# A change to a kernel

A Trainium2 kernel in raw Bass. Each change is traced through the code before it is run; then its result is given, and at the end why.

## The inputs

From the reference program:

~~~python
D_MODEL = 1024
BATCH = 1
SEQ = 256
DEPTH = 1
DEC_BATCH = 8
DEC_SEQ = 8
PAST_LEN = 2048
PAGE_SIZE = 128
N_MEM = 256
D_A = D_MODEL // 2
CONV_A = 3
D_B = D_MODEL // 2
CONV_B = 31
N_XHEADS = 4
XHEAD_DIM = D_MODEL // 8
D_X = N_XHEADS * XHEAD_DIM
N_BRANCH = 3
D_IN = 3 * D_A + 2 * D_B + D_X + N_BRANCH * D_MODEL
N_EXPERTS = 32
TOP_K = 4
D_FF = D_MODEL
SWIGLU_LIMIT = 7.0
SWIGLU_ALPHA = 1.702
MOE_BLOCK = 128
EPS = 1e-5
kernel_name = 'hybrid_gatedconv_conformer_memxattn_moe_step'
_drawn_inputs = setup_inputs
def setup_inputs(seed: int = 0) -> dict:
    key = jax.random.key(seed)
    ks = jax.random.split(key, 40)
    D = D_MODEL
    L = DEPTH
    def nrm(k, shape, scale):
        return scale * jax.random.normal(k, shape, jnp.float32)
    return {
        'x_prompt': nrm(ks[0], (BATCH, SEQ, D), 1.0),
        'x_sample': nrm(ks[1], (DEC_BATCH, DEC_SEQ, D), 1.0),
        'mem_prompt': nrm(ks[2], (BATCH, N_MEM, D), 1.0),
        'state_conv_a': nrm(ks[3], (L, DEC_BATCH, CONV_A - 1, D_A), 1.0),
        'state_conv_b': nrm(ks[4], (L, DEC_BATCH, CONV_B - 1, D_B), 0.5),
        'cache_mem_k': nrm(ks[5], (L, DEC_BATCH, N_MEM, N_XHEADS, XHEAD_DIM), 1.0),
        'cache_mem_v': nrm(ks[6], (L, DEC_BATCH, N_MEM, N_XHEADS, XHEAD_DIM), 1.0),
        'norm_mix': 1.0 + nrm(ks[7], (L, D), 0.02),
        'w_in': nrm(ks[8], (L, D, D_IN), D ** -0.5),
        'w_conv_a': nrm(ks[9], (L, CONV_A, D_A), CONV_A ** -0.5),
        'w_out_a': nrm(ks[10], (L, D_A, D), D_A ** -0.5),
        'w_conv_b': nrm(ks[11], (L, CONV_B, D_B), CONV_B ** -0.5),
        'b_conv_b': nrm(ks[12], (L, D_B), 0.02),
        'ln_conv_b_g': 1.0 + nrm(ks[13], (L, D_B), 0.02),
        'ln_conv_b_b': nrm(ks[14], (L, D_B), 0.02),
        'w_out_b': nrm(ks[15], (L, D_B, D), D_B ** -0.5),
        'norm_mem': 1.0 + nrm(ks[16], (L, D), 0.02),
        'w_mem_kv': nrm(ks[17], (L, D, 2 * D_X), D ** -0.5),
        'w_out_x': nrm(ks[18], (L, D_X, D), D_X ** -0.5),
        'w_o': nrm(ks[19], (L, D, D), D ** -0.5),
        'norm_ffn': 1.0 + nrm(ks[20], (L, D), 0.02),
        'w_router': nrm(ks[21], (L, D, N_EXPERTS), D ** -0.5),
        'b_router': nrm(ks[22], (L, N_EXPERTS), 0.01),
        'w_gu': nrm(ks[23], (L, N_EXPERTS, D, 2 * D_FF), D ** -0.5),
        'b_gu': nrm(ks[24], (L, N_EXPERTS, 2 * D_FF), 0.01),
        'w_dn': nrm(ks[25], (L, N_EXPERTS, D_FF, D), D_FF ** -0.5),
        'b_dn': nrm(ks[26], (L, N_EXPERTS, D), 0.01),
        'norm_final': 1.0 + nrm(ks[27], (D,), 0.02),
    }
def setup_inputs(seed=0):
    import zlib
    import numpy as np
    out = dict(_drawn_inputs(seed))
    spreads = {}
    factors = {'ln_conv_b_b': 2.735,
     'norm_mem': 2.854,
     'b_router': 3.011,
     'b_gu': 8.0,
     'b_dn': 8.0,
     'norm_final': 9.64,
     'ln_conv_b_g': 2.717}
    for name, (base, spread) in spreads.items():
        noise = np.random.default_rng([zlib.crc32(name.encode()), seed]).standard_normal(out[name].shape)
        drawn = base * np.exp(spread * noise) if base else spread * noise
        out[name] = __import__('jax').numpy.asarray(drawn.astype(out[name].dtype))
    for name, factor in factors.items():
        out[name] = (out[name] * factor).astype(out[name].dtype)
    return out
~~~

## The kernel

This version passes the check below. Parts that the changes do not touch are left out, as marked.

~~~python
import concourse.bass as bass
from concourse import mybir
from contextlib import ExitStack
F32 = mybir.dt.float32
I32 = mybir.dt.int32
U32 = mybir.dt.uint32
ALU = mybir.AluOpType
ACT = mybir.ActivationFunctionType
AX = mybir.AxisListType
P = 128
D = 1024
KT = D // P
SEQ = 256
NS, LS = 8, 8
T = SEQ + NS * LS
TT = 3
ROWS = [P, P, T - 2 * P]
# ... lines 18 to 20 left out
HEADS, HD = 4, 128
MEM = 256
NE, TOPK = 32, 4
EPS = 1e-5
LIMIT, ALPHA = 7.0, 1.702
SLOTS = 6
# ... lines 27 to 34 stand in the diff
EXTB = PADB + SEQ + NS * (PADB + LS)
CHUNKS = ["val", "gate", "c", "h", "k", "v", "q", "b",
          "gA0", "oA", "s0", "gA1", "s1",
          "gB0", "oB", "s2", "gB1", "s3",
# ... lines 39 to 43 left out
STREAM = [(0, c) for c in range(4)]
# ... lines 45 to 47 left out
AT = {ec: m for m, ec in enumerate(STREAM)}
# ... lines 49 to 69 left out
def program(nc, a, o, ctx):
    def sb(name, shape, dt=F32):
        return ctx.enter_context(nc.sbuf_tensor(name, shape, dt))
    def sem(name):
        return ctx.enter_context(nc.semaphore(name))
    ring = sb("ring", [P, SLOTS, 4096])
    X = sb("X", [P, TT, D])
    XN = sb("XN", [P, TT, D])
    arena = sb("arena", [P, 19872])
    PS = ctx.enter_context(nc.psum_tensor("PS", [P, 8, 512], F32))
    def view(at, *dims):
        n = 1
        for d in dims:
            n *= d
        v = arena[:, at:at + n]
        names = "abcdef"[:len(dims)]
        if len(dims) > 1:
            v = v.rearrange(f"p ({' '.join(names)}) -> p {' '.join(names)}",
                            **{names[i]: dims[i] for i in range(1, len(dims))})
        return v
# ... lines 90 to 98 left out
    merged = view(10208, KT, T)
# ... lines 100 to 121 left out
    L = view(9216, TT, NE)
    top = view(9312, TT, 8)
    idxf = view(9336, TT, 8)
    idxu = view(9360, TT, 8).bitcast(U32)
    M = view(9384, TT, NE)
    R = view(9480, TT, NE)
    EX = view(9576, TT, NE)
# ... lines 129 to 136 stand in the diff
    maxi = view(9858, 2).bitcast(I32)
    gsel = view(9860, TT, TOPK)
# ... lines 139 to 154 stand in the diff
    Zs = view(16352, 2, 512)
    bias = view(17376, D)
    nffnB = view(18400, D)
    normfin = view(18400, D)
    final = XN
    ident = sb("ident", [P, P])
    ones = sb("ones", [P, P])
    onesC = sb("onesC", [P, P])
# ... lines 163 to 170 stand in the diff
    wr = sb("wr", [P, KT, NE])
    br = sb("br", [1, NE])
    ss = sb("ss", [P, 8])
    rstd = sb("rstd", [P, 8])
    eps = sb("eps", [P, 1])
    mx = sb("mx", [P, 12, 2])
    sm = sb("sm", [P, 12, 2])
    WB, WA, BB, LG, LB = 0, CB, CB + CA, CB + CA + 1, CB + CA + 2
# ... lines 179 to 188 left out
    outs, consts = sem("outs"), sem("consts")
# ... lines 190 to 195 left out
    dve_chain, act_chain = sem("dve_chain"), sem("act_chain")
    convb_done, conva_done = sem("convb_done"), sem("conva_done")
    mean_done, centred, squared, var_done, ln_std, ln_scaled, branchB = (
        sem(s) for s in ("mean_done", "centred", "squared", "var_done", "ln_std", "ln_scaled", "branchB"))
# ... lines 200 to 213 stand in the diff
    yr_in = [sem(f"yr_in{i}") for i in range(TOPK)]
# ... lines 215 to 230 stand in the diff
    wgu = a["w_gu"][0].rearrange("e (p k) n -> e p k n", p=P)
# ... lines 232 to 236 left out
    def slot(n, k):
        return ring[:, slot_of(n), :].rearrange("p (k n) -> p k n", k=k)
    def moe_ring(m, k):
        s = moe_slot(m)
        v = ring[:, s, :] if s < SLOTS else ring_low[:, s - SLOTS, :]
        return v.rearrange("p (k n) -> p k n", k=k)
# ... lines 243 to 254 stand in the diff
        sp.dma_start(X[:, 0:2, :], x_p).then_inc(x_in, 16)
        sp.dma_start(X[0:ROWS[2], 2, :], x_s).then_inc(x_in, 16)
        def mixer_chunk(n):
# ... lines 258 to 273 left out
            else:
                t = 4 * int(name[2])
# ... lines 276 to 282 stand in the diff
            mixer_chunk(n)
# ... lines 284 to 316 left out
        for w in range(1, WINDOWS):
            with sp.If(most > WIN * w):
# ... lines 319 to 327 left out
                for m in range(RING):
                    expert_chunk(m).then_inc(over_back, 16)
                sp.nop()
            sp.nop()
        for m in range(RING, NCH):
# ... lines 333 to 338 stand in the diff
                .then_inc(yr_in[r], 16)
            sp.dma_start(yr(r)[0:ROWS[2], 2, :], y_rows[r * T + 2 * P:(r + 1) * T, :]).then_inc(yr_in[r], 16)
# ... lines 341 to 345 left out
    def _(pool):
# ... lines 347 to 352 left out
        nc.gpsimd.affine_select(out=ident[:], in_=ident[:], compare_op=ALU.not_equal, fill=1.0, base=0,
                                pattern=[[-1, P]], channel_multiplier=1).then_inc(consts, 1)
        nc.gpsimd.affine_select(out=before[:], in_=before[:], compare_op=ALU.is_gt, fill=0.0, base=0,
# ... lines 356 to 371 stand in the diff
            nc.gpsimd.tensor_tensor(dst_p, dst_p, t[:, 0:SEQ], ALU.mult)
            nc.gpsimd.tensor_tensor(dst_s, dst_s, t[:, SEQ:T].rearrange("p (s l) -> p s l", s=NS), ALU.mult) \
# ... lines 374 to 381 left out
        nc.gpsimd.tensor_copy(newA[:].rearrange("p c (s r) -> p c s r", s=NS), zA()[:, :, :, LS:]).then_inc(so_packed, 1)
# ... lines 383 to 417 stand in the diff
            scatter(sems, v, NE - 1)
        pool.wait_ge(h_out, 32)
        pool.wait_ge(cnt_ready, 1)
# ... lines 421 to 431 stand in the diff
        act.dma_start(memx[:], a["mem_prompt"][0].rearrange("(t p) d -> p t d", p=P)).then_inc(mem_in, 16)
# ... lines 433 to 446 left out
        def link(ins):
            chain[0] += 1
            ins.then_inc(act_chain, 1)
            act.wait_ge(act_chain, chain[0])
        act.wait_ge(x_in, 32)
        act.wait_ge(consts, 1)
        for tt in range(TT):
            link(nc.scalar.activation(junk[0:ROWS[tt], :], X[0:ROWS[tt], tt, :], ACT.Square,
                                      accum_out=ss[0:ROWS[tt], tt:tt + 1]))
# ... lines 456 to 458 left out
        for c0, c1, rows in ((0, 2, P), (2, 3, ROWS[2]), (3, 5, P)):
            nc.scalar.activation(ss[0:rows, c0:c1], ss[0:rows, c0:c1], ACT.Sqrt, bias=eps[0:rows, :],
                                 scale=1.0 / D).then_inc(ffn_sq, 1)
# ... lines 462 to 498 left out
        for i, (dst, n) in enumerate(((outB[:, 0], 4 * PADB), (outB[:, 1], 4 * PADB), (outBp, PADB),
                                      (outA, NS * PADA), (outAp, PADA))):
# ... lines 501 to 527 left out
        for ct in range(CT):
            nc.scalar.activation(convB[:, ct, :], convB[:, ct, :], ACT.Silu, bias=CW[:, ct, LB:LB + 1],
                                 scale=CW[:, ct, LG:LG + 1]).then_inc(branchB, 1)
# ... lines 531 to 562 left out
        act.wait_ge(merged_ready, 16)
        act.wait_ge(y_done, 24)
# ... lines 565 to 596 stand in the diff
                                 ACT.Copy).then_inc(sems["xT_ready"], 1)
        def move_out(sems, v, e):
            act.wait_ge(sems["dn_done"], NE * v + e + 1)
            if NE * v + e:
                act.wait_ge(sems["scattered"], 32 * (NE * v + e))
            nc.scalar.activation(Zs[:], PS[:, 4:6, :], ACT.Copy).then_inc(sems["zs_ready"], 1)
        def window(sems, v):
            move_tokens(sems, v, 0)
            for e in range(NE):
# ... lines 606 to 611 left out
                act.wait_ge(sems["ta_done"], NE * v + e + 1)
# ... lines 613 to 636 stand in the diff
                                      ACT.Square, accum_out=ss[0:ROWS[tt], tt:tt + 1]))
        for c0, c1, rows in ((0, 2, P), (2, 3, ROWS[2])):
            nc.scalar.activation(ss[0:rows, c0:c1], ss[0:rows, c0:c1], ACT.Sqrt, bias=eps[0:rows, :],
                                 scale=1.0 / D).then_inc(ffn_sq, 1)
    @block.vector
    def _(dve):
        chain = [0]
        def tick(ins):
            chain[0] += 1
            ins.then_inc(dve_chain, 1)
# ... lines 647 to 652 stand in the diff
        for tt in range(TT):
            nc.vector.tensor_scalar(XN[0:ROWS[tt], tt, :], X[0:ROWS[tt], tt, :], rstd[0:ROWS[tt], tt:tt + 1], None,
                                    ALU.mult).then_inc(x_normed, 1)
# ... lines 656 to 678 left out
        def conv(width, ext, zs, out, w0, pad, ct, bias_col, done):
            prev = None
            out_s = out[:, ct, SEQ:T].rearrange("p (s l) -> p s l", s=NS)
            for t in range(width):
                wt = CW[:, ct, w0 + t:w0 + t + 1]
                for dst, src in ((out[:, ct, 0:SEQ], ext[:, ct, t:t + SEQ]), (out_s, zs[:, :, t:t + LS])):
# ... lines 685 to 691 left out
                    else:
                        ins = nc.vector.scalar_tensor_tensor(dst, src, wt, dst, ALU.mult, ALU.add)
# ... lines 694 to 755 left out
        sample_out(NS - 1)
# ... lines 757 to 845 stand in the diff
# ... lines 846 to 848 left out
                    .then_inc(sems["gu_read"], 1)
                dve.wait_ge(sems["gu_read"], n)
                nc.vector.scalar_tensor_tensor(ubuf[:], ubuf[:], 1.0, gbuf[:], ALU.add, ALU.mult) \
                    .then_inc(sems["prod"], 1)
                dve.wait_ge(sems["prod"], n)
                dve.wait_ge(sems["sig_done"], n)
                nc.vector.tensor_tensor(ubuf[:], ubuf[:], sbuf[:], ALU.mult).then_inc(sems["act_ready"], 1)
        dve.wait_ge(cnt_ready, 1)
# ... lines 857 to 868 stand in the diff
                if r:
# ... lines 870 to 876 stand in the diff
        for tt in range(TT):
            r = ROWS[tt]
            nc.vector.scalar_tensor_tensor(final[0:r, tt, :], X[0:r, tt, :], rstd[0:r, tt:tt + 1], normfin[0:r, :],
                                           ALU.mult, ALU.mult).then_inc(fin_out, 1)
    @block.tensor
    def _(pe):
        mm = nc.tensor.matmul
        def tr(out, in_):
            n = in_.shape[0]
            return nc.tensor.transpose(out, in_, ident[0:n, 0:n])
# ... lines 887 to 917 left out
        def arrive(n):
            pe.wait_ge(loaded[slot_of(n)], arrived(n))
        def chunk(name):
            return CHUNKS.index(name)
# ... lines 922 to 963 left out
        for i, (src, n) in enumerate(zip(sources, (4 * PADB, 4 * PADB, PADB, NS * PADA, PADA))):
# ... lines 965 to 1077 left out
            gate_tile(g)
# ... lines 1079 to 1135 stand in the diff
                pe.wait_ge(sems["actT_ready"], NE * v + max(e - 1, 0))
            for k in range(KT):
                last = tr(PS[:, 6 + k // 4, (k % 4) * WIN:(k % 4 + 1) * WIN], XG[:, k * P:(k + 1) * P])
# ... lines 1139 to 1162 left out
            pe.wait_ge(sems["act_ready"], NE * v + e + 1)
# ... lines 1164 to 1168 left out
            last.then_inc(sems["ta_done"], 1)
# ... lines 1170 to 1181 left out
            last.then_inc(sems["dn_done"], 1)
# ... lines 1183 to 1196 left out
        def window(sems, v):
# ... lines 1198 to 1202 left out
                    pe.wait_ge(sems["gu_read"], n)
# ... lines 1204 to 1207 left out
                    pe.wait_ge(sems["actT_ready"], n)
                    if n > 1:
                        pe.wait_ge(sems["zs_ready"], n - 1)
                    either(e - 1, down, sems, v)
                turn_act(sems, v, e)
            pe.wait_ge(sems["actT_ready"], NE * (v + 1))
# ... lines 1214 to 1229 stand in the diff
        "norm_final"]
_OUTS = [("y_prompt", (1, SEQ, D)), ("y_sample", (NS, LS, D)), ("new_a_prompt", (1, 1, PADA, CH)),
         ("new_b_prompt", (1, 1, PADB, CH)), ("new_k", (1, 1, MEM, HEADS, HD)), ("new_v", (1, 1, MEM, HEADS, HD)),
         ("new_a_sample", (1, NS, PADA, CH)), ("new_b_sample", (1, NS, PADB, CH))]
def kernel(**inputs):
# ... lines 1235 to 1240 left out
    for name in _INS:
        x = _np.ascontiguousarray(inputs[name])
        arrays[f"in_{name}"] = x
        ins[name] = nc.dram_tensor(f"in_{name}", x.shape, _mybir.dt.from_np(x.dtype), kind="ExternalInput").ap()
    for name, shape in _OUTS:
        outs[name] = nc.dram_tensor(f"out_{name}", shape, _mybir.dt.float32, kind="ExternalOutput").ap()
# ... lines 1247 to 1249 left out
~~~

## The check

Each version is built for the chip and then run in the instruction-level simulator with its race detector on. The run must end, and the outputs must be finite and agree with the reference within bounds. A version can fail by a data race, a semaphore race, a deadlock, NaN or inf, wrong values, a read of memory that it has not written, or a refusal by the build. The simulator fills memory that was never written with NaN and refuses most reads of bytes that still belong to an earlier tile.

## Change 1, to the kernel above

~~~diff
--- before.py
+++ after.py
@@ -27,8 +27,6 @@
 WIN, BLK = 128, 64
 WINDOWS = -(-T // WIN)
 RING = 8
-TABROWS = WINDOWS * WIN
-TABINTS = 388
 SKIP = 1 << 22
 PADA, PADB = CA - 1, CB - 1
 EXTA = PADA + SEQ + NS * (PADA + LS)
@@ -129,8 +127,8 @@
     R8 = view(9672, TT, 8)
     R8i = view(9696, TT, 8).bitcast(I32)
     lowi = view(9720, TT, 8).bitcast(I32)
-    highi = view(9744, TT, 8).bitcast(I32)
-    place = view(9768, TT, 8).bitcast(I32)
+    slotf = view(9744, TT, 8)
+    slotw = view(9768, TT, 8)
     cntf = view(9792, NE)
     cnti = view(9824, NE).bitcast(I32)
     maxf = view(9856, 2)
@@ -139,16 +137,19 @@
     gden = view(9872, TT)
     gates = view(9876, TT, TOPK)
     GD = view(9888, TT, NE)
-    spare = view(9984, 4)
+    hits = view(9984, TOPK, NE)
+    rowdest = view(10112, NE)
     gbuf = view(10208, 2, 512)
     ubuf = view(11232, 2, 512)
-    TG = view(12256, NE * 4).bitcast(I32)
-    ZI = view(12384, 2, NE * 4).bitcast(I32)
+    TG = [view(12256 + NE * i, NE).bitcast(I32) for i in range(2)]
+    ZI = [view(12320 + 2 * NE * i, 2, NE).bitcast(I32) for i in range(2)]
     h2T = view(12768, KT, T)
-    junk2 = view(14304, D)
-    GT = view(13200, T)
-    bdn = view(10208, D)
+    slots = view(14048, TT, TOPK, P)
+    entries = view(15584, TT, TOPK, 2, NE)
+    junk2 = view(16352, D)
+    GT = view(10208, T)
     gpick = view(12768, TT, TOPK, NE)
+    picks = view(19424, TT, TOPK, NE)
     sbuf = view(12768, 2, 512)
     actT = view(13792, 2, 4, P)
     XG = view(15328, D)
@@ -163,8 +164,9 @@
     before = sb("before", [P, P])
     iota_e = sb("iota_e", [P, NE])
     iota_r = sb("iota_r", [P, NE])
-    value = sb("value", [P, TT, TOPK, 4], I32)
-    skip = sb("skip", [P, TABINTS], I32)
+    iota_s = sb("iota_s", [P, WIN])
+    worth = sb("worth", [P, TT, TOPK, 2])
+    skip = sb("skip", [P, 1])
     CW = sb("CW", [P, CT, CA + CB + 3])
     nmix = sb("nmix", [P, KT])
     nmem = sb("nmem", [P, KT])
@@ -200,14 +202,13 @@
     sc_done, mx_ready, exp_done, p_ready = sem("sc_done"), sem("mx_ready"), sem("exp_done"), sem("p_ready")
     pt_done, pt_read, o_done, o_read = sem("pt_done"), sem("pt_read"), sem("o_done"), sem("o_read")
     kts_done, kts_read = sem("kts_done"), sem("kts_read")
-    y_done, gated, merged_ready, wo_half, wo_done, x2_ready = (
-        sem(s) for s in ("y_done", "gated", "merged_ready", "wo_half", "wo_done", "x2_ready"))
+    y_done, gated, merged_ready, wo_done, x2_ready = (
+        sem(s) for s in ("y_done", "gated", "merged_ready", "wo_done", "x2_ready"))
     ffn_sq, ffn_normed, ht_done, ht_read, logits_done = (
         sem(s) for s in ("ffn_sq", "ffn_normed", "ht_done", "ht_read", "logits_done"))
-    top_ready, exp4, masks_ready, pos_done, cnt_ready = (
-        sem(s) for s in ("top_ready", "exp4", "masks_ready", "pos_done", "cnt_ready"))
-    nffn_in, bias_in, tab_clear, h_out, placed, tab_out, tab_in = (
-        sem(s) for s in ("nffn_in", "bias_in", "tab_clear", "h_out", "placed", "tab_out", "tab_in"))
+    top_ready, exp4, masks_ready, pos_done, cnt_done, cnt_ready = (
+        sem(s) for s in ("top_ready", "exp4", "masks_ready", "pos_done", "cnt_done", "cnt_ready"))
+    nffn_in, bias_in, h_out = (sem(s) for s in ("nffn_in", "bias_in", "h_out"))
     gates_ready, summed = (sem(s) for s in ("gates_ready", "summed"))
     bdn_in, dense_ready, gt_done, gt_ready, bd_done, bd_added = (
         sem(s) for s in ("bdn_in", "dense_ready", "gt_done", "gt_ready", "bd_done", "bd_added"))
@@ -215,16 +216,15 @@
     fin_in, fin_out = sem("fin_in"), sem("fin_out")
     def expert_sems(tag):
         names = ("chunk_used", "gathered", "xt_turned", "xT_ready", "gu_done", "g_ready", "gu_read", "sig_done",
-                 "prod", "act_ready", "ta_done", "actT_ready", "dn_done", "zs_ready", "scattered")
+                 "prod", "act_ready", "ta_done", "actT_ready", "dn_done", "zs_ready", "scattered",
+                 "listed", "table_done", "tg_ready", "dest_ready", "moved", "zi_ready")
         return {s: sem(tag + s) for s in names}
     over_loaded = [sem(f"over_loaded{i}") for i in range(RING)]
     main, over = expert_sems(""), expert_sems("over_")
-    over_tab, over_tab_in, over_back = sem("over_tab"), sem("over_tab_in"), sem("over_back")
+    over_back = sem("over_back")
     h_rows = nc.dram_tensor("h_rows", (T, D), F32, kind="Internal").ap()
     y_rows = nc.dram_tensor("y_rows", (TOPK * T, D), F32, kind="Internal").ap()
     y_half = y_rows.rearrange("r (h c) -> (r h) c", h=2)
-    tab = nc.dram_tensor("tab", (P * TABINTS // 4, 4), I32, kind="Internal").ap()
-    tabf = tab.rearrange("n i -> (n i)")
     w_in = a["w_in"][0].rearrange("(p k) n -> p k n", p=P)
     w_kv = a["w_mem_kv"][0].rearrange("(p k) n -> p k n", p=P)
     w_o = a["w_o"][0].rearrange("(t p) n -> p t n", p=P)
@@ -243,12 +243,17 @@
     def samples(n):
         v = ring[:, slot_of(n), :].rearrange("p (f s m c) -> p f s m c", f=2, s=2, m=2)
         return v[:, 0], v[:, 1]
+    def turn_half(tt, half):
+        if tt < 2:
+            return PS[:, (6, 0)[tt] + half, :].rearrange("p (k t) -> p k t", k=4)
+        return PS[:, 2, 256 * half:256 * half + 256].rearrange("p (k t) -> p k t", k=4)
     def moe_loaded(m):
         s = moe_slot(m)
         return loaded[s] if s < SLOTS else low_in[s - SLOTS]
     def yr(r):
         m = AT[(NE - 1, r)]
         return moe_ring(m, 4)[:, 0:TT, :]
+    bdn = moe_ring(AT[(NE - 1, 1)], 4)[:, TT, :]
     block = ctx.enter_context(nc.Block())
     @block.sync
     def _(sp):
@@ -276,7 +281,7 @@
                 sp.dma_start(slot(n, 4), w_o[:, t:t + 4, :]).then_inc(loaded[slot_of(n)], 16)
         used_up = {name: (z_done, 4 * (i + 1)) for i, name in enumerate(("val", "gate", "c", "h", "q", "b"))}
         used_up |= {"k": (kv_done, 2), "v": (kv_done, 4), "s0": (o_done, HEADS + 2), "s1": (o_done, HEADS + 4),
-                    "s2": (o_done, HEADS + 6), "s3": (o_done, HEADS + 8), "wo0": (wo_half, 1), "wo1": (wo_done, 3)}
+                    "s2": (o_done, HEADS + 6), "s3": (o_done, HEADS + 8), "wo0": (wo_done, 3), "wo1": (wo_done, 3)}
         for i, b in enumerate("ABX"):
             used_up |= {f"g{b}0": (y_done, 8 * i + 4), f"g{b}1": (y_done, 8 * i + 8), f"o{b}": (y_done, 8 * i + 8)}
         for n in range(NMIX):
@@ -333,6 +338,7 @@
             free(main, 0, m - RING)
             expert_chunk(m).then_inc(moe_loaded(m), 16)
         sp.wait_ge(main["gu_done"], NE)
+        sp.dma_start(bdn[0:NE, :], a["b_dn"][0]).then_inc(bdn_in, 16)
         for r in range(TOPK):
             sp.wait_ge(main["scattered"], 32 * (NE - TOPK + r + 1))
             sp.dma_start(yr(r)[:, 0:2, :], y_rows[r * T:r * T + 2 * P, :].rearrange("(t p) d -> p t d", p=P)) \
@@ -356,16 +362,13 @@
                                 pattern=[[1, P]], channel_multiplier=-1)
         nc.gpsimd.iota(iota_e[:], [[1, NE]], base=0, channel_multiplier=0, allow_small_or_imprecise_dtypes=True)
         nc.gpsimd.iota(iota_r[:], [[512, NE]], base=512, channel_multiplier=0, allow_small_or_imprecise_dtypes=True)
-        nc.gpsimd.iota(value[:, :, :, 0], [[P, TT], [0, TOPK]], base=0, channel_multiplier=1)
-        for h in range(2):
-            nc.gpsimd.iota(value[:, :, :, 1 + h], [[2 * P, TT], [-2 * T, TOPK]], base=2 * T * (TOPK - 1) + h,
-                           channel_multiplier=2)
-        nc.gpsimd.memset(value[:, :, :, 3], 0)
-        nc.gpsimd.memset(skip[:], SKIP).then_inc(consts, 1)
+        nc.gpsimd.iota(iota_s[:], [[1, WIN]], base=0, channel_multiplier=0, allow_small_or_imprecise_dtypes=True)
+        nc.gpsimd.iota(worth[:, :, :, 0], [[P, TT], [0, TOPK]], base=-SKIP, channel_multiplier=1,
+                       allow_small_or_imprecise_dtypes=True)
+        nc.gpsimd.iota(worth[:, :, :, 1], [[2 * P, TT], [-2 * T, TOPK]], base=2 * T * (TOPK - 1) - SKIP,
+                       channel_multiplier=2, allow_small_or_imprecise_dtypes=True).then_inc(consts, 1)
         nc.gpsimd.memset(extA[:, :, 0:PADA], 0.0)
         nc.gpsimd.memset(extB[:, :, 0:PADB], 0.0).then_inc(consts, 1)
-        pool.wait_ge(consts, 4)
-        pool.dma_start(tab.rearrange("(p a) i -> p (a i)", p=P), skip[:]).then_inc(tab_clear, 16)
         def product(j, dst_p, dst_s, k):
             pool.wait_ge(z_read, j + 1)
             t = tmp[:, j % 2, :]
@@ -383,35 +386,28 @@
         for ct in range(CT):
             pool.wait_ge(conva_done, ct + 1)
             product(20 + ct, convA[:, ct, 0:SEQ], convA[:, ct, SEQ:T].rearrange("p (s l) -> p s l", s=NS), 8 + ct)
-        pool.wait_ge(x2_ready, 3)
-        nc.gpsimd.memset(L[:], 0.0)
-        nc.gpsimd.memset(R[:], 0.0).then_inc(consts, 1)
-        pool.wait_ge(tab_clear, 16)
-        pool.wait_ge(placed, 1)
-        for j in range(TOPK):
-            for tt in range(TT):
-                r = ROWS[tt]
-                nc.gpsimd.indirect_dma_start(
-                    out=tab, out_offset=bass.IndirectOffsetOnAxis(ap=place[0:r, tt, j:j + 1], axis=0),
-                    in_=value[0:r, tt, j, :], in_offset=None).then_inc(tab_out, 16)
         def gather(sems, v, e):
             if 32 * v + e:
                 pool.wait_ge(sems["xt_turned"], NE * v + e)
             nc.gpsimd.indirect_dma_start(
                 out=XG[:], out_offset=None, in_=h_rows,
-                in_offset=bass.IndirectOffsetOnAxis(ap=TG[:, 4 * e:4 * e + 1], axis=0),
+                in_offset=bass.IndirectOffsetOnAxis(ap=TG[int(sems is over)][:, e:e + 1], axis=0),
                 bounds_check=T - 1, oob_is_err=False).then_inc(sems["gathered"], 16)
         def scatter(sems, v, e):
             pool.wait_ge(sems["zs_ready"], NE * v + e + 1)
             for b in range(2):
                 nc.gpsimd.indirect_dma_start(
-                    out=y_half, out_offset=bass.IndirectOffsetOnAxis(ap=ZI[:, b, 4 * e + 1:4 * e + 2], axis=0),
+                    out=y_half, out_offset=bass.IndirectOffsetOnAxis(ap=ZI[int(sems is over)][:, b, e:e + 1], axis=0),
                     in_=Zs[:, b, :], in_offset=None,
                     bounds_check=2 * TOPK * T - 1, oob_is_err=False).then_inc(sems["scattered"], 16)
         def window(sems, v):
+            pool.wait_ge(sems["tg_ready"], v + 1)
             gather(sems, v, 0)
+            gather(sems, v, 1)
+            pool.wait_ge(sems["zi_ready"], v + 1)
             for e in range(1, NE):
-                gather(sems, v, e)
+                if e > 1:
+                    gather(sems, v, e)
                 if e >= 2:
                     scatter(sems, v, e - 2)
             scatter(sems, v, NE - 2)
@@ -421,11 +417,9 @@
         most = pool.value_load(maxi[0:1, 0:1], min_val=0, max_val=T)
         for w in range(1, WINDOWS):
             with pool.If(most > WIN * w):
-                pool.wait_ge(over_tab_in, 48 * (w - 1) + 48)
                 window(over, w - 1)
                 pool.nop()
             pool.nop()
-        pool.wait_ge(tab_in, 48)
         window(main, 0)
     @block.scalar
     def _(act):
@@ -565,32 +559,35 @@
         act.dma_start(nffnB[:], a["norm_ffn"].partition_broadcast(P)).then_inc(nffn_in, 16)
         for g in range(2):
             act.dma_start(bias[32 * g:32 * g + 32, :], a["b_gu"][0][:, g * D:(g + 1) * D]).then_inc(bias_in, 16)
+        def keep_rows(tt):
+            rows = h_rows[tt * P:tt * P + ROWS[tt], :]
+            act.dma_start(rows, XN[0:ROWS[tt], tt, :]).then_inc(h_out, 16)
+        def norm(tt):
+            r = ROWS[tt]
+            act.wait_ge(x2_ready, tt + 1)
+            link(nc.scalar.activation(junk2[0:r, :], X[0:r, tt, :], ACT.Square, accum_out=ss[0:r, tt:tt + 1]))
+            nc.scalar.activation(ss[0:r, tt:tt + 1], ss[0:r, tt:tt + 1], ACT.Sqrt, bias=eps[0:r, :],
+                                 scale=1.0 / D).then_inc(ffn_sq, 1)
+        def turned(tt):
+            r = ROWS[tt]
+            act.wait_ge(ht_done, 2 * tt + 2)
+            nc.scalar.activation(h2T[:, 4:8, tt * P:tt * P + r], turn_half(tt, 1), ACT.Copy).then_inc(ht_read, 1)
+        norm(0)
+        act.wait_ge(ffn_normed, 1)
+        keep_rows(0)
+        turned(0)
+        norm(1)
+        act.wait_ge(ffn_normed, 2)
+        keep_rows(1)
+        norm(2)
+        turned(1)
+        act.wait_ge(ffn_normed, 4)
+        keep_rows(2)
+        turned(2)
         for tt in range(TT):
-            act.wait_ge(x2_ready, tt + 1)
-            link(nc.scalar.activation(junk2[0:ROWS[tt], :], X[0:ROWS[tt], tt, :], ACT.Square,
-                                      accum_out=ss[0:ROWS[tt], tt:tt + 1]))
-        for c0, c1, rows in ((0, 2, P), (2, 3, ROWS[2])):
-            nc.scalar.activation(ss[0:rows, c0:c1], ss[0:rows, c0:c1], ACT.Sqrt, bias=eps[0:rows, :],
-                                 scale=1.0 / D).then_inc(ffn_sq, 1)
-        act.dma_start(bdn[0:NE, :], a["b_dn"][0]).then_inc(bdn_in, 16)
-        for k in range(1, KT, 2):
-            act.wait_ge(ht_done, k + 1)
-            nc.scalar.activation(h2T[:, k, :], PS[:, k, 0:T], ACT.Copy).then_inc(ht_read, 1)
-        act.dma_start(h_rows[0:2 * P, :].rearrange("(t p) d -> p t d", p=P), XN[:, 0:2, :]).then_inc(h_out, 16)
-        act.dma_start(h_rows[2 * P:T, :], XN[0:ROWS[2], 2, :]).then_inc(h_out, 16)
-        act.wait_ge(top_ready, 1)
-        for tt in range(TT):
-            last = nc.scalar.activation(EX[:, tt, :], L[:, tt, :], ACT.Exp, bias=ss[:, 4 + tt:5 + tt])
-        last.then_inc(exp4, 1)
-        act.wait_ge(gt_done, 1)
-        nc.scalar.activation(GT[0:NE, :], PS[0:NE, 0, P:P + T], ACT.Copy).then_inc(gt_ready, 1)
-        def load_tables(w, signal):
-            rows = tabf[4 + WIN * w * 128:4 + WIN * (w + 1) * 128]
-            act.dma_start(TG[:], rows.rearrange("(s x) -> s x", x=128)).then_inc(signal, 16)
-            for h in range(2):
-                rows = tabf[4 + h + WIN * w * 128:4 + h + WIN * (w + 1) * 128]
-                act.dma_start(ZI[64 * h:64 * h + 64, :, :], rows.rearrange("(b s x) -> s b x", b=2, x=128)) \
-                    .then_inc(signal, 16)
+            r = ROWS[tt]
+            act.wait_ge(top_ready, tt + 1)
+            nc.scalar.activation(EX[0:r, tt, :], L[0:r, tt, :], ACT.Exp, bias=ss[0:r, 4 + tt:5 + tt]).then_inc(exp4, 1)
         def move_tokens(sems, v, e):
             act.wait_ge(sems["xt_turned"], NE * v + e + 1)
             nc.scalar.activation(xT[:].rearrange("p k t -> p (k t)"), PS[:, 6:8, :].rearrange("p a b -> p (a b)"),
@@ -613,24 +610,19 @@
                 nc.scalar.activation(actT[:].rearrange("p b j t -> p b (j t)"), PS[:, 6:8, :], ACT.Copy) \
                     .then_inc(sems["actT_ready"], 1)
             move_out(sems, v, NE - 1)
-        act.wait_ge(tab_out, 16 * TOPK * TT)
         act.wait_ge(cnt_ready, 1)
-        act.wait_ge(gates_ready, 1)
         most = act.value_load(maxi[0:1, 0:1], min_val=0, max_val=T)
         for w in range(1, WINDOWS):
             with act.If(most > WIN * w):
-                if w > 1:
-                    act.wait_ge(over["gathered"], 16 * NE * (w - 1))
-                    act.wait_ge(over["scattered"], 32 * NE * (w - 1))
-                load_tables(w, over_tab_in)
                 window(over, w - 1)
                 act.wait_ge(over["gathered"], 16 * NE * w)
                 act.wait_ge(over["scattered"], 32 * NE * w)
                 act.nop()
             act.nop()
-        load_tables(0, tab_in)
         act.dma_start(normfin[:], a["norm_final"].partition_broadcast(P)).then_inc(fin_in, 16)
         window(main, 0)
+        act.wait_ge(gt_done, 1)
+        nc.scalar.activation(GT[0:NE, :], PS[0:NE, 7, 0:T], ACT.Copy).then_inc(gt_ready, 1)
         for tt in range(TT):
             act.wait_ge(summed, (TOPK - 1) * TT + tt + 1)
             link(nc.scalar.activation(gbuf[0:ROWS[tt]].rearrange("p a b -> p (a b)"), X[0:ROWS[tt], tt, :],
@@ -647,6 +639,8 @@
             return chain[0]
         def link(ins):
             dve.wait_ge(dve_chain, tick(ins))
+        link(nc.vector.memset(skip[0:64, :], float(SKIP)))
+        link(nc.vector.memset(skip[64:128, :], float(SKIP + 1)))
         dve.wait_ge(ffn_sq, 3)
         for c0, c1, rows in ((0, 2, P), (2, 3, ROWS[2]), (3, 5, P)):
             link(nc.vector.reciprocal(rstd[0:rows, c0:c1], ss[0:rows, c0:c1]))
@@ -757,89 +751,107 @@
         for g in range(16, 24):
             gate_tile(g)
         dve.wait_ge(x_again, 32)
-        for tt in range(TT):
+        def add_x(tt):
             r = ROWS[tt]
             dve.wait_ge(wo_done, tt + 1)
-            nc.vector.tensor_tensor(X[0:r, tt, :].rearrange("p (a b) -> p a b", a=2), PS[0:r, 2 * tt:2 * tt + 2, :],
-                                    X[0:r, tt, :].rearrange("p (a b) -> p a b", a=2), ALU.add).then_inc(x2_ready, 1)
-        dve.wait_ge(ffn_sq, 5)
-        for c0, c1, rows in ((0, 2, P), (2, 3, ROWS[2])):
-            link(nc.vector.reciprocal(rstd[0:rows, c0:c1], ss[0:rows, c0:c1]))
+            if tt < 2:
+                x = X[:, tt, :].rearrange("p (a b) -> p a b", a=2)
+                nc.vector.tensor_tensor(x, PS[:, 2 * tt:2 * tt + 2, :], x, ALU.add).then_inc(x2_ready, 1)
+            else:
+                for h in range(2):
+                    x = X[0:r, tt, h * 512:(h + 1) * 512]
+                    last = nc.vector.tensor_tensor(x, PS[64 * h:64 * h + r, 4, :], x, ALU.add)
+                last.then_inc(x2_ready, 1)
+        def norm(tt):
+            r = ROWS[tt]
+            dve.wait_ge(ffn_sq, 3 + tt + 1)
+            link(nc.vector.reciprocal(rstd[0:r, tt:tt + 1], ss[0:r, tt:tt + 1]))
+            parts = 1 if tt < 2 else 2
+            for i in range(parts):
+                k0, k1 = i * KT // parts, (i + 1) * KT // parts
+                nc.vector.scalar_tensor_tensor(
+                    XN[0:r, tt, :].rearrange("p (k q) -> p k q", k=KT)[:, k0:k1, :],
+                    X[0:r, tt, :].rearrange("p (q k) -> p k q", k=KT)[:, k0:k1, :], rstd[0:r, tt:tt + 1],
+                    nffnB[0:r, :].rearrange("p (q k) -> p k q", k=KT)[:, k0:k1, :],
+                    ALU.mult, ALU.mult).then_inc(ffn_normed, 1)
+        def turned(tt):
+            r = ROWS[tt]
+            dve.wait_ge(ht_done, 2 * tt + 1)
+            nc.vector.tensor_copy(h2T[:, 0:4, tt * P:tt * P + r], turn_half(tt, 0)).then_inc(ht_read, 1)
+        def choose(tt):
+            r = ROWS[tt]
+            dve.wait_ge(logits_done, tt + 1)
+            link(nc.vector.tensor_copy(L[0:r, tt, :], PS[0:r, 5, tt * NE:(tt + 1) * NE]))
+            link(nc.vector.max(top[0:r, tt, :], L[0:r, tt, :]))
+            link(nc.vector.max_index(idxu[0:r, tt, :], top[0:r, tt, :], L[0:r, tt, :]))
+            link(nc.vector.tensor_copy(idxf[0:r, tt, :], idxu[0:r, tt, :]))
+            link(nc.vector.tensor_tensor(hits[0:r], iota_e[0:r, None, :].to_broadcast([r, TOPK, NE]),
+                                         idxf[0:r, tt, 0:TOPK, None].to_broadcast([r, TOPK, NE]), ALU.is_equal))
+            link(nc.vector.tensor_reduce(M[0:r, tt, :], hits[0:r].rearrange("p j e -> p e j"), AX.X, ALU.add))
+            dve.sem_inc(masks_ready, 1)
+            nc.vector.tensor_scalar(ss[0:r, 4 + tt:5 + tt], top[0:r, tt, 0:1], -1.0, None, ALU.mult) \
+                .then_inc(top_ready, 1)
+        def list_slots(sems, tt, where):
+            r = ROWS[tt]
+            nc.vector.tensor_tensor(entries[0:r, tt], picks[0:r, tt, :, None, :].to_broadcast([r, TOPK, 2, NE]),
+                                    worth[0:r, tt, :, :, None].to_broadcast([r, TOPK, 2, NE]), ALU.mult)
+            nc.vector.tensor_tensor(slots[0:r, tt], iota_s[0:r, None, :].to_broadcast([r, TOPK, WIN]),
+                                    where[0:r, tt, 0:TOPK, None].to_broadcast([r, TOPK, WIN]), ALU.is_equal) \
+                .then_inc(sems["listed"], 1)
+        def order(tt):
+            r = ROWS[tt]
+            dve.wait_ge(pos_done, tt + 1)
+            bank, col = (3, tt * NE) if tt < 2 else (4, 0)
+            link(nc.vector.tensor_tensor(R[0:r, tt, :], PS[0:r, bank, col:col + NE], M[0:r, tt, :], ALU.mult))
+            link(nc.vector.max(R8[0:r, tt, :], R[0:r, tt, :]))
+            link(nc.vector.tensor_copy(R8i[0:r, tt, :], R8[0:r, tt, :]))
+            nc.vector.tensor_tensor(picks[0:r, tt], R[0:r, tt, None, :].to_broadcast([r, TOPK, NE]),
+                                    R8[0:r, tt, 0:TOPK, None].to_broadcast([r, TOPK, NE]), ALU.is_equal)
+            link(nc.vector.tensor_scalar(lowi[0:r, tt, :], R8i[0:r, tt, :], 511, None, ALU.bitwise_and))
+            link(nc.vector.tensor_copy(slotf[0:r, tt, :], lowi[0:r, tt, :]))
+            list_slots(main, tt, slotf)
+        def tables(sems, v):
+            i = int(sems is over)
+            dve.wait_ge(sems["table_done"], v + 1)
+            nc.vector.tensor_scalar(TG[i], PS[:, 6, 0:NE], float(SKIP), None, ALU.add).then_inc(sems["tg_ready"], 1)
+            nc.vector.tensor_copy(rowdest, PS[:, 6, NE:2 * NE]).then_inc(sems["dest_ready"], 1)
+            dve.wait_ge(sems["moved"], v + 1)
+            nc.vector.tensor_scalar(ZI[i], PS[:, 5, 128:128 + 2 * NE].rearrange("p (b e) -> p b e", b=2), skip[:, 0:1],
+                                    None, ALU.add).then_inc(sems["zi_ready"], 1)
+        add_x(0)
         dve.wait_ge(nffn_in, 16)
-        for tt in range(TT):
-            r = ROWS[tt]
-            nc.vector.scalar_tensor_tensor(XN[0:r, tt, :].rearrange("p (k q) -> p k q", k=KT),
-                                           X[0:r, tt, :].rearrange("p (q k) -> p k q", k=KT), rstd[0:r, tt:tt + 1],
-                                           nffnB[0:r, :].rearrange("p (q k) -> p k q", k=KT),
-                                           ALU.mult, ALU.mult).then_inc(ffn_normed, 1)
-        for k in range(0, KT, 2):
-            dve.wait_ge(ht_done, k + 1)
-            nc.vector.tensor_copy(h2T[:, k, :], PS[:, k, 0:T]).then_inc(ht_read, 1)
-        dve.wait_ge(logits_done, 1)
-        dve.wait_ge(consts, 5)
-        nc.vector.tensor_copy(L[:, 0:2, :], PS[:, 0, 0:2 * NE].rearrange("p (t e) -> p t e", t=2))
-        link(nc.vector.tensor_copy(L[0:ROWS[2], 2, :], PS[0:ROWS[2], 0, 2 * NE:3 * NE]))
-        for tt in range(TT):
-            last = nc.vector.max(top[:, tt, :], L[:, tt, :])
-        link(last)
-        for tt in range(TT):
-            nc.vector.max_index(idxu[:, tt, :], top[:, tt, :], L[:, tt, :])
-        last = nc.vector.tensor_scalar(ss[:, 4:4 + TT], top[:, :, 0], -1.0, None, ALU.mult)
-        last.then_inc(top_ready, 1)
-        dve.wait_ge(top_ready, 1)
-        link(nc.vector.tensor_copy(idxf[:], idxu[:]))
-        for j in range(TOPK):
-            for tt in range(TT):
-                i1 = idxf[:, tt, j:j + 1]
-                if j == 0:
-                    last = nc.vector.tensor_scalar(M[:, tt, :], iota_e[:], i1, None, ALU.is_equal)
-                else:
-                    last = nc.vector.scalar_tensor_tensor(M[:, tt, :], iota_e[:], i1, M[:, tt, :], ALU.is_equal,
-                                                          ALU.add)
-            link(last)
-        nc.vector.memset(spare[:, 0:1], 0.0).then_inc(masks_ready, 1)
-        dve.wait_ge(pos_done, 1)
-        for tt in range(TT):
-            r = ROWS[tt]
-            last = nc.vector.tensor_tensor(R[0:r, tt, :], PS[0:r, 1, tt * NE:(tt + 1) * NE], iota_r[0:r, :], ALU.add)
-        link(last)
-        for tt in range(TT):
-            r = ROWS[tt]
-            last = nc.vector.tensor_tensor(R[0:r, tt, :], R[0:r, tt, :], M[0:r, tt, :], ALU.mult)
-        link(last)
-        for tt in range(TT):
-            last = nc.vector.max(R8[:, tt, :], R[:, tt, :])
-        link(last)
-        link(nc.vector.tensor_copy(R8i[:], R8[:]))
-        nc.vector.tensor_scalar(lowi[:], R8i[:], 511, 5, ALU.bitwise_and, ALU.logical_shift_left)
-        link(nc.vector.tensor_scalar(highi[:], R8i[:], 9, None, ALU.logical_shift_right))
-        nc.vector.tensor_tensor(place[:], lowi[:], highi[:], ALU.add).then_inc(placed, 1)
-        link(nc.vector.tensor_copy(cntf[:], PS[:, 1, TT * NE:(TT + 1) * NE]))
+        norm(0)
+        turned(0)
+        add_x(1)
+        norm(1)
+        choose(0)
+        order(0)
+        add_x(2)
+        turned(1)
+        norm(2)
+        choose(1)
+        turned(2)
+        order(1)
+        choose(2)
+        order(2)
+        dve.wait_ge(cnt_done, 1)
+        link(nc.vector.tensor_copy(cntf[:], PS[:, 7, 0:NE]))
         link(nc.vector.tensor_reduce(maxf[:, 0:1], cntf[:], AX.X, ALU.max))
         nc.vector.tensor_copy(cnti[:], cntf[:])
         nc.vector.tensor_copy(maxi[:, 0:1], maxf[:, 0:1]).then_inc(cnt_ready, 1)
-        dve.wait_ge(exp4, 1)
+        tables(main, 0)
         for tt in range(TT):
-            for j in range(TOPK):
-                last = nc.vector.scalar_tensor_tensor(gpick[:, tt, j, :], R[:, tt, :], R8[:, tt, j:j + 1], EX[:, tt, :],
-                                                      ALU.is_equal, ALU.mult)
-        link(last)
-        link(nc.vector.tensor_reduce(gsel[:].rearrange("p t j -> p (t j)"),
-                                     gpick[:].rearrange("p t j e -> p (t j) e"), AX.X, ALU.add))
-        link(nc.vector.tensor_reduce(gden[:], gsel[:], AX.X, ALU.add))
-        link(nc.vector.reciprocal(gden[:], gden[:]))
-        for tt in range(TT):
-            last = nc.vector.tensor_scalar(gates[:, tt, :], gsel[:, tt, :], gden[:, tt:tt + 1], None, ALU.mult)
-        last.then_inc(gates_ready, 1)
-        link(nc.vector.tensor_tensor(GD[:], EX[:], M[:], ALU.mult))
-        for tt in range(TT):
-            last = nc.vector.tensor_scalar(GD[:, tt, :], GD[:, tt, :], gden[:, tt:tt + 1], None, ALU.mult)
+            r = ROWS[tt]
+            dve.wait_ge(exp4, tt + 1)
+            link(nc.vector.tensor_tensor(gpick[0:r, tt], picks[0:r, tt],
+                                         EX[0:r, tt, None, :].to_broadcast([r, TOPK, NE]), ALU.mult))
+            link(nc.vector.tensor_reduce(gsel[0:r, tt, :], gpick[0:r, tt], AX.X, ALU.add))
+            link(nc.vector.tensor_reduce(gden[0:r, tt:tt + 1], gsel[0:r, tt, :], AX.X, ALU.add))
+            link(nc.vector.reciprocal(gden[0:r, tt:tt + 1], gden[0:r, tt:tt + 1]))
+            nc.vector.tensor_scalar(gates[0:r, tt, :], gsel[0:r, tt, :], gden[0:r, tt:tt + 1], None, ALU.mult)
+            last = nc.vector.scalar_tensor_tensor(GD[0:r, tt, :], EX[0:r, tt, :], gden[0:r, tt:tt + 1], M[0:r, tt, :],
+                                                  ALU.mult, ALU.mult)
         last.then_inc(dense_ready, 1)
-        for tt in range(TT):
-            r = ROWS[tt]
-            dve.wait_ge(bd_done, tt + 1)
-            x = X[0:r, tt, :].rearrange("p (a b) -> p a b", a=2)
-            nc.vector.tensor_tensor(x, PS[0:r, 2 + 2 * tt:4 + 2 * tt, :], x, ALU.add).then_inc(bd_added, 1)
         def window(sems, v):
             for e in range(NE):
                 n = NE * v + e + 1
@@ -857,12 +869,31 @@
         most = dve.value_load(maxi[0:1, 0:1], min_val=0, max_val=T)
         for w in range(1, WINDOWS):
             with dve.If(most > WIN * w):
+                if w > 1:
+                    dve.wait_ge(over["scattered"], 32 * NE * (w - 1))
+                link(nc.vector.tensor_scalar(slotw[:], slotf[:], -float(WIN * w), None, ALU.add))
+                for tt in range(TT):
+                    list_slots(over, tt, slotw)
+                tables(over, w - 1)
                 window(over, w - 1)
                 dve.nop()
             dve.nop()
         window(main, 0)
+        def add_bias(tt):
+            r = ROWS[tt]
+            dve.wait_ge(bd_done, tt + 1)
+            for h in range(2):
+                x = X[0:r, tt, h * 512:(h + 1) * 512]
+                src = PS[:, 2 * tt + h, :] if tt < 2 else PS[64 * h:64 * h + r, 6, :]
+                last = nc.vector.tensor_tensor(x, src, x, ALU.add)
+            last.then_inc(bd_added, 1)
         for r in range(TOPK):
             j = TOPK - 1 - r
+            if r == TOPK - 1:
+                for tt in range(TT):
+                    dve.wait_ge(summed, (r - 1) * TT + tt + 1)
+                    add_bias(tt)
+                dve.wait_ge(bd_added, TT)
             dve.wait_ge(yr_in[r], 32)
             for tt in range(TT):
                 n = ROWS[tt]
@@ -870,7 +901,7 @@
                     dve.wait_ge(summed, (r - 1) * TT + tt + 1)
                 nc.vector.scalar_tensor_tensor(X[0:n, tt, :], yr(r)[0:n, tt, :], gates[0:n, tt, j:j + 1], X[0:n, tt, :],
                                                ALU.mult, ALU.add).then_inc(summed, 1)
-        dve.wait_ge(ffn_sq, 7)
+        dve.wait_ge(ffn_sq, 8)
         for c0, c1, rows in ((0, 2, P), (2, 3, ROWS[2])):
             link(nc.vector.reciprocal(rstd[0:rows, c0:c1], ss[0:rows, c0:c1]))
         dve.wait_ge(fin_in, 16)
@@ -1079,57 +1110,79 @@
         pe.wait_ge(merged_ready, 16)
         pe.wait_ge(z_read, 48)
         for c in range(2):
-            n = chunk(f"wo{c}")
-            arrive(n)
-            w = slot(n, 4)
-            for tt in range(TT):
-                r = ROWS[tt]
+            arrive(chunk(f"wo{c}"))
+        def out_proj(tt, ks):
+            r = ROWS[tt]
+            for k in ks:
+                w = slot(chunk(f"wo{k // 4}"), 4)
                 for half in range(2):
-                    for k in range(4):
-                        last = mm(PS[0:r, 2 * tt + half, :], merged[:, 4 * c + k, tt * P:tt * P + r],
-                                  w[:, k, half * 512:(half + 1) * 512], start=c == 0 and k == 0, stop=c == 1 and k == 3)
-                if c == 1:
-                    last.then_inc(wo_done, 1)
-            if c == 0:
-                last.then_inc(wo_half, 1)
-        pe.wait_ge(ffn_normed, 3)
-        for k in range(KT):
-            for tt in range(TT):
-                r = ROWS[tt]
-                last = tr(PS[:, k, tt * P:tt * P + r], XN[0:r, tt, k * P:(k + 1) * P])
-            last.then_inc(ht_done, 1)
-        pe.wait_ge(ht_read, KT)
+                    dst = PS[:, 2 * tt + half, :] if tt < 2 else PS[64 * half:64 * half + r, 4, :]
+                    last = mm(dst, merged[:, k, tt * P:tt * P + r], w[:, k % 4, half * 512:(half + 1) * 512],
+                              start=k == 0, stop=k == KT - 1)
+            return last
+        def turn_rows(tt):
+            r = ROWS[tt]
+            if tt:
+                pe.wait_ge(x2_ready, tt)
+            for k in range(KT):
+                if k % 4 == 0:
+                    pe.wait_ge(ffn_normed, (1, 2, 3 + k // 4)[tt])
+                last = tr(turn_half(tt, k // 4)[:, k % 4, :], XN[0:r, tt, k * P:(k + 1) * P])
+                if k % 4 == 3:
+                    last.then_inc(ht_done, 1)
+        def logits(tt):
+            r = ROWS[tt]
+            out = PS[0:r, 5, tt * NE:(tt + 1) * NE]
+            mm(out, ones[0:1, 0:r], br[0:1, :], start=True, stop=False)
+            pe.wait_ge(ht_read, 2 * (tt + 1))
+            for k in range(KT):
+                last = mm(out, h2T[:, k, tt * P:tt * P + r], wr[:, k, :], start=False, stop=k == KT - 1)
+            last.then_inc(logits_done, 1)
+        def positions(tt):
+            r = ROWS[tt]
+            pe.wait_ge(x2_ready, 2 if tt < 2 else 3)
+            out = PS[0:r, 3, tt * NE:(tt + 1) * NE] if tt < 2 else PS[0:r, 4, 0:NE]
+            mm(out, ones[0:1, 0:r], iota_r[0:1, :], start=True, stop=False)
+            for t0 in range(tt):
+                mm(out, ones[:, 0:r], M[:, t0, :], start=False, stop=False)
+            pe.wait_ge(masks_ready, tt + 1)
+            mm(out, before[0:r, 0:r], M[0:r, tt, :], start=False, stop=True).then_inc(pos_done, 1)
+        def table_part(sems, v, tt):
+            r = ROWS[tt]
+            pe.wait_ge(sems["listed"], TT * v + tt + 1)
+            for j in range(TOPK):
+                last = mm(PS[:, 6, 0:2 * NE], slots[0:r, tt, j, :], entries[0:r, tt, j].rearrange("p x e -> p (x e)"),
+                          start=tt == 0 and j == 0, stop=tt == TT - 1 and j == TOPK - 1)
+            return last
+        def move_dest(sems, v):
+            pe.wait_ge(sems["dest_ready"], v + 1)
+            for b in range(2):
+                for h in range(2):
+                    c = 128 + NE * b
+                    last = mm(PS[64 * h:64 * h + 64, 5, c:c + NE], ident[:, b * BLK:(b + 1) * BLK], rowdest,
+                              start=True, stop=True)
+            last.then_inc(sems["moved"], 1)
+        out_proj(0, range(KT)).then_inc(wo_done, 1)
+        out_proj(1, range(KT)).then_inc(wo_done, 1)
+        turn_rows(0)
+        logits(0)
+        out_proj(2, range(4))
+        positions(0)
+        out_proj(2, range(4, KT)).then_inc(wo_done, 1)
+        turn_rows(1)
+        logits(1)
+        turn_rows(2)
+        positions(1)
+        logits(2)
+        positions(2)
         for tt in range(TT):
             r = ROWS[tt]
-            out = PS[0:r, 0, tt * NE:(tt + 1) * NE]
-            for k in range(KT):
-                mm(out, h2T[:, k, tt * P:tt * P + r], wr[:, k, :], start=k == 0, stop=False)
-            last = mm(out, ones[0:1, 0:r], br[0:1, :], start=False, stop=True)
-        last.then_inc(logits_done, 1)
-        pe.wait_ge(masks_ready, 1)
+            last = mm(PS[:, 7, 0:NE], ones[0:r, :], M[0:r, tt, :], start=tt == 0, stop=tt == TT - 1)
+        last.then_inc(cnt_done, 1)
         for tt in range(TT):
-            r = ROWS[tt]
-            out = PS[0:r, 1, tt * NE:(tt + 1) * NE]
-            for t0 in range(tt):
-                mm(out, ones[:, 0:r], M[:, t0, 0:NE], start=t0 == 0, stop=False)
-            mm(out, before[0:r, 0:r], M[0:r, tt, 0:NE], start=tt == 0, stop=True)
-        for tt in range(TT):
-            r = ROWS[tt]
-            last = mm(PS[:, 1, TT * NE:(TT + 1) * NE], ones[0:r, :], M[0:r, tt, 0:NE], start=tt == 0, stop=tt == TT - 1)
-        last.then_inc(pos_done, 1)
-        pe.wait_ge(dense_ready, 1)
-        for tt in range(TT):
-            r = ROWS[tt]
-            last = tr(PS[0:NE, 0, P + tt * P:P + tt * P + r], GD[0:r, tt, :])
-        last.then_inc(gt_done, 1)
-        pe.wait_ge(gt_ready, 1)
-        pe.wait_ge(bdn_in, 16)
-        for tt in range(TT):
-            r = ROWS[tt]
-            for half in range(2):
-                last = mm(PS[0:r, 2 + 2 * tt + half, :], GT[0:NE, tt * P:tt * P + r],
-                          bdn[0:NE, half * 512:(half + 1) * 512], start=True, stop=True)
-            last.then_inc(bd_done, 1)
+            last = table_part(main, 0, tt)
+        last.then_inc(main["table_done"], 1)
+        move_dest(main, 0)
         def turn_tokens(sems, v, e):
             pe.wait_ge(sems["gathered"], 16 * (NE * v + e + 1))
             if NE * v + max(e - 1, 0):
@@ -1214,16 +1267,33 @@
             pe.wait_ge(sems["zs_ready"], NE * (v + 1) - 1)
             either(NE - 1, down, sems, v)
         pe.wait_ge(bias_in, 32)
-        pe.wait_ge(bd_added, TT)
         pe.wait_ge(cnt_ready, 1)
         most = pe.value_load(maxi[0:1, 0:1], min_val=0, max_val=T)
         for w in range(1, WINDOWS):
             with pe.If(most > WIN * w):
+                for tt in range(TT):
+                    last = table_part(over, w - 1, tt)
+                last.then_inc(over["table_done"], 1)
+                move_dest(over, w - 1)
                 window(over, w - 1)
                 pe.wait_ge(over_back, 16 * RING * w)
                 pe.nop()
             pe.nop()
         window(main, 0)
+        pe.wait_ge(main["gu_read"], NE)
+        pe.wait_ge(dense_ready, 1)
+        for tt in range(TT):
+            r = ROWS[tt]
+            last = tr(PS[0:NE, 7, tt * P:tt * P + r], GD[0:r, tt, :])
+        last.then_inc(gt_done, 1)
+        pe.wait_ge(gt_ready, 1)
+        pe.wait_ge(bdn_in, 16)
+        for tt in range(TT):
+            r = ROWS[tt]
+            for half in range(2):
+                dst = PS[:, 2 * tt + half, :] if tt < 2 else PS[64 * half:64 * half + r, 6, :]
+                last = mm(dst, GT[0:NE, tt * P:tt * P + r], bdn[0:NE, half * 512:(half + 1) * 512], start=True, stop=True)
+            last.then_inc(bd_done, 1)
 _INS = ["x_prompt", "x_sample", "mem_prompt", "state_conv_a", "state_conv_b", "cache_mem_k", "cache_mem_v",
         "norm_mix", "w_in", "w_conv_a", "w_out_a", "w_conv_b", "b_conv_b", "ln_conv_b_g", "ln_conv_b_b", "w_out_b",
         "norm_mem", "w_mem_kv", "w_out_x", "w_o", "norm_ffn", "w_router", "b_router", "w_gu", "b_gu", "w_dn", "b_dn",
~~~

### Trace

1. The hunks, in order.
- Constants: table sizes removed.
- Arena: `slotf`, `slotw`, `hits`, `rowdest`, paired `TG`/`ZI`, `slots` at 14048, `entries` at 15584, `junk2` at 16352, `GT` at 10208 and `picks` at 19424. `h2T` stays at 12768.
- SBUF: `iota_s`, `worth` and a [P,1] `skip` replace `value` and the old `skip`.
- Semaphores: `cnt_done`, `listed`, `table_done`, `tg_ready`, `dest_ready`, `moved`, `zi_ready` are added. `wo_half`, `placed` and the `tab_*` names go, with the DRAM `tab`.
- Helper `turn_half`; Sync: `bdn` in a ring slot, and the release of `wo0`.
- GpSimd: iotas for `worth`; the table scatter is gone; gathers wait `tg_ready`, scatters wait `zi_ready`.
- ScalarE: per-tile `norm`, `keep_rows`, `turned`, Exp; `GT` after the window.
- VectorE: per-tile `add_x`, `norm`, `turned`, `choose`, `order`; then `tables` and `add_bias`.
- TensorE: per-tile `out_proj`, `turn_rows`, `logits`, `positions`, `table_part`, `move_dest`; the bias product moves to the end.

2. Arena extents, in fp32 words. `hits` is 4*32 = 128 words, 9984..10112. `rowdest` is 10112..10144, below `gbuf` at 10208. `TG` is 12256..12288 and 12288..12320; `ZI` is 12320..12384 and 12384..12448. `entries` is 3*4*2*32 = 768 words, 15584..16352. `junk2` is 16352..17376, below `bias`. `picks` is 3*4*32 = 384 words, 19424..19808, inside 19872. These fit.

3. `h2T = view(12768, KT, T)` with KT = 8 and T = 256 + 64 = 320 takes 2560 words: 12768..15328. `slots = view(14048, TT, TOPK, P)` takes 1536 words: 14048..15584. 14048 − 12768 = 1280 = 4*320, so `slots` begins exactly at `h2T[:, 4, 0]` and covers `h2T[:, 4:8, :]`. Per tile: `slots[0]` = 14048..14560, `slots[1]` = 14560..15072, `slots[2]` = 15072..15584. Are the lifetimes disjoint? That depends on the interleaving below.

4. VectorE order: `add_x(0)`, `norm(0)`, `turned(0)`, `add_x(1)`, `norm(1)`, `choose(0)`, `order(0)`, `add_x(2)`, `turned(1)`, `norm(2)`, `choose(1)`, `turned(2)`, `order(1)`, `choose(2)`, `order(2)`. Each `order(tt)` ends in `list_slots(main, tt, slotf)`, which writes `slots[0:r, tt]`. So `slots[0]` is written, and `slots[1]` may be written, before the last `logits` has finished with `h2T`.

5. First trip, tile 0. `order(0)` waits `pos_done` 1, after `logits(0)`, so the tile 0 reads of `h2T` are past. ScalarE then runs `norm(1)`, `norm(2)`, `turned(1)`. `norm(2)` waits `x2_ready` 3, which comes from `add_x(2)`, behind `list_slots(main, 0)` on VectorE. So `turned(1)` follows the slot write and is ordered with it. But it writes `h2T[:, 4:8, 128:256]`: for k=4 that is 14176..14304, and for k=5 14496..14624. The first lies inside `slots[0]`, j=1 (14176..14304), exactly. Tile 0's j=1 one-hots are replaced by activations before `table_part` reads them. On that path alone the token table is wrong.

6. Middle trip, tile 1. TensorE runs `logits(1)`, `turn_rows(2)`, `positions(1)`, `logits(2)`. `positions(1)` raises `pos_done` to 2. VectorE's `order(1)` waits `pos_done` 2 and then writes `slots[1]`, 14560..15072. Meanwhile `logits(2)` waits only `ht_read` 6 and reads `h2T[:, k, 256:320]`: for k=5, 14624..14688, and for k=6, 14944..15008. Both lie inside `slots[1]`. Does anything hold `order(1)` until those reads end? VectorE's wait for `logits_done` 3 is in `choose(2)`, which comes after `order(1)`. Does anything hold `logits(2)` until after the slot write? It waits `ht_read` 6; VectorE's last such increment is `turned(2)`, before `order(1)`. No semaphore joins the write and the read in either direction.

7. ScalarE against the same write: `turned(2)` waits `ht_done` 6 and writes `h2T[:, 4:8, 256:320]`, including those same words. `order(1)` waits on nothing ScalarE raises at that stage. ScalarE's copy and VectorE's one-hot write are therefore unordered too, write against write. The Trainium skill's architecture page says engines run in parallel and that unsynchronised access to one memory is a real hazard.

8. PSUM, tile 2. `turn_half(2, half)` puts both halves in bank 2, columns 0..256 and 256..512, all partitions. `turn_rows(2)` raises `ht_done` to 5 after k=3 and goes on with k=4..7 once `ffn_normed` is 4, already raised by `norm(2)`. VectorE's `turned(2)` waits `2 * tt + 1` = 5 and reads bank 2 while TensorE may still write it. ScalarE's `turned(2)` at `ht_done` 6 may read bank 2 at the same time as VectorE. The skill's PSUM page says two engines on one bank and quadrant collide even on disjoint columns, reads against reads included. A second unordered access.

9. Other banks. Bank 5: VectorE's read of logits for tile 0 precedes `masks_ready` 1, awaited in `positions(0)` before `logits(1)`; tile 1 likewise through `positions(1)`. Bank 3: `order(0)` reads it before `turned(1)`, whose `ht_read` `logits(1)` awaits, before `positions(1)` writes; ordered. Bank 4: the halves of `out_proj(2)` use partitions 0..63 and 64..127, separate quadrants, so their start flags do not clear each other; `positions(2)` waits `x2_ready` 3. Bank 6 for the table: `turn_half(0, 0)` was read long before.

10. Remaining new operands. `skip` is written by two memsets on halves 0..63 and 64..127 before `tables` reads it. `iota_s` and `worth` are set on GpSimd before `consts` rises to 3. `yr(r)` uses `[:, 0:TT]`, so `bdn` at row TT = 3 of the ring slot is separate from it. `ffn_sq` totals 3 + 3 + 2 = 8, matching `dve.wait_ge(ffn_sq, 8)`.

11. Weighing. Steps 6 and 7 give a data race in SBUF on every schedule, since no wait links the two sides; step 8 adds a bank conflict. Step 5 would give wrong values at the end, but the race detector should speak during the run, before the outputs are compared. The forecast is a failure by data race, with `slots[0:r, 1]` against `h2T` for tile 2, or bank 2, as the place.

Verdict before the run: it fails with a data race (chance of passing: 4 in 100).

### Result

The version failed with a semaphore race.

~~~text
SemaphoreRace: Activation (I-2805) increments semaphore 176:h_out from 32 to 48 and is not ordered after Pool (I-1386)'s wait for it >= 32, which can be met by Activation (I-2789) (incremented it to 16), Activation (I-2797) (incremented it to 32) and also by Activation (I-2797) (incremented it to 32) and this update: on hardware the wait may pass after either.
~~~

## Why change 1 failed

Another version passed the same check. Against the failing version (the hunks that bear on the fault; 5 others are left out):

~~~diff
--- before.py
+++ after.py
@@ -143,10 +143,10 @@
     ubuf = view(11232, 2, 512)
     TG = [view(12256 + NE * i, NE).bitcast(I32) for i in range(2)]
     ZI = [view(12320 + 2 * NE * i, 2, NE).bitcast(I32) for i in range(2)]
-    h2T = view(12768, KT, T)
-    slots = view(14048, TT, TOPK, P)
-    entries = view(15584, TT, TOPK, 2, NE)
-    junk2 = view(16352, D)
+    h2T = view(12768, 2, KT, P)
+    slots = view(14816, TT, TOPK, P)
+    entries = view(16352, TT, TOPK, 2, NE)
+    junk2 = view(8192, D)
     GT = view(10208, T)
     gpick = view(12768, TT, TOPK, NE)
     picks = view(19424, TT, TOPK, NE)
@@ -246,7 +246,7 @@
     def turn_half(tt, half):
         if tt < 2:
             return PS[:, (6, 0)[tt] + half, :].rearrange("p (k t) -> p k t", k=4)
-        return PS[:, 2, 256 * half:256 * half + 256].rearrange("p (k t) -> p k t", k=4)
+        return PS[:, 2 + half, 0:256].rearrange("p (k t) -> p k t", k=4)
     def moe_loaded(m):
         s = moe_slot(m)
         return loaded[s] if s < SLOTS else low_in[s - SLOTS]
@@ -412,7 +412,7 @@
                     scatter(sems, v, e - 2)
             scatter(sems, v, NE - 2)
             scatter(sems, v, NE - 1)
-        pool.wait_ge(h_out, 32)
+        pool.wait_ge(h_out, 48)
         pool.wait_ge(cnt_ready, 1)
         most = pool.value_load(maxi[0:1, 0:1], min_val=0, max_val=T)
         for w in range(1, WINDOWS):
@@ -871,7 +871,8 @@
             with dve.If(most > WIN * w):
                 if w > 1:
                     dve.wait_ge(over["scattered"], 32 * NE * (w - 1))
-                link(nc.vector.tensor_scalar(slotw[:], slotf[:], -float(WIN * w), None, ALU.add))
+                nc.vector.tensor_scalar(slotw[:], slotf[:], -float(WIN * w), None, ALU.add).then_inc(over["shifted"], 1)
+                dve.wait_ge(over["shifted"], w)
                 for tt in range(TT):
                     list_slots(over, tt, slotw)
                 tables(over, w - 1)
~~~

The cause is a count. The old code stored `h_rows` with two DMAs on `h_out`: 16 + 16 = 32, the value in `pool.wait_ge(h_out, 32)`. `keep_rows` now runs for tiles 0, 1 and 2, each with `.then_inc(h_out, 16)`, so the total is 48 while the wait stays at 32. The message has I-2789 reaching 16, I-2797 reaching 32, and I-2805 going from 32 to 48 without being ordered after the wait of Pool I-1386.

No other wait replaces it. `cnt_ready` implies that `keep_rows(2)` was issued, since ScalarE issues it before `turned(2)`, which `logits(2)` awaits. It does not imply that the rows landed. In the kernel before the change, the wait equalled the full total.

The deciding rule comes from the message, and the Trainium skill's DMA page agrees: only the full increment means that the data has landed, and DMAs in flight sharing a semaphore can fill each other's count. `pool.wait_ge(h_out, 48)` cures it, being the sum of all three. A chip could be harmed too (not run): the gather could read `h_rows` before every tile's rows had arrived.

The trace in hindsight. No step counted `h_out`. Step 1 names `keep_rows` without its increments, and step 10 recounts `ffn_sq` only. Three calls of `.then_inc(h_out, 16)` against the unchanged `pool.wait_ge(h_out, 32)` showed the fault.

Steps 5 to 8 recount correctly: `h2T[:, 4, 128:256]` is 14176..14304, the tile 2 reads are 14624..14688 and 14944..15008, and both `turn_half(2, …)` halves share bank 2. These faults are real by the code, but the run did not report them. The passing version has none of them: `h2T` ends at 14816 where `slots` begins, and tile 2 uses banks 2 and 3. Step 11 wrongly took them as met first.

Another place went unvisited: `link(` on `slotw` inside `dve.If` advances the Python `chain` even when the branch is skipped, so a later `link` would wait for ever (not run). The repair gives it the `shifted` semaphore.

To carry over. When a change splits DMAs that share a semaphore into more transfers, recount the total of their increments against every wait on that semaphore, including waits on another engine that stand in the kernel but in no hunk of the diff.
